# A change to a kernel

A Trainium2 kernel in raw Bass. Each change is traced through the code before it is run; then its result is given, and at the end why.

## The inputs

From the reference program:

~~~python
D_MODEL = 1024
BATCH = 1
SEQ = 256
DEPTH = 1
HEAD_DIM = 64
RWKV_HEADS = 8
RWKV_WIDTH = RWKV_HEADS * HEAD_DIM
ATT_HEADS = 8
ATT_WIDTH = ATT_HEADS * HEAD_DIM
IDX_HEADS = 8
IDX_DIM = 64
DECAY_RANK = 64
AAA_RANK = 64
GATE_RANK = 128
MAX_TOPK = 256
Q_BLOCK = 128
ROPE_THETA = 10000.0
D_FF = ((8 * D_MODEL // 3 + 255) // 256) * 256
NORM_EPS = 1e-6
LNX_EPS = 64e-5
RWKV_COLS = 3 * RWKV_WIDTH + DECAY_RANK + AAA_RANK + GATE_RANK
ATT_COLS = 3 * ATT_WIDTH
IDX_COLS = IDX_HEADS * IDX_DIM + IDX_DIM + IDX_HEADS
GATE_COLS = 2 * D_MODEL
IN_COLS = RWKV_COLS + ATT_COLS + IDX_COLS + GATE_COLS
GDN_HEADS = 8
GDN_DK = 128
GDN_DV = 128
GDN_CONV = 4
GDN_CHUNK = 64
DIL_PATTERN = ((128, 1), (512, 4), (2048, 16))
DIL_HEADS_PER_GROUP = 4
DIL_HD = 128
DIL_BLOCK = 128
N_EXPERTS = 64
TOP_K = 8
N_GROUPS = 8
TOPK_GROUPS = 4
D_EXPERT = 256
D_SHARED = 256
ROUTE_SCALE = 2.5
MOE_TOKEN_BLOCK = 512
EPS = 1e-6
GDN_QK_W = GDN_HEADS * GDN_DK
GDN_V_W = GDN_HEADS * GDN_DV
def setup_inputs(seed=0):
    out = dict(first_inputs(seed))
    for name, value in second_inputs(seed + 1).items():
        if name != "x":
            out[name + "_2"] = value
    return out
def setup_inputs(seed=0):
    import zlib
    import numpy as np
    out = dict(_drawn_inputs(seed))
    spreads = {}
    factors = {'k_k': 4.288,
     'lnx_b': 3.96,
     'g_mix_2': 2.706,
     'gdn_norm_g_2': 3.918,
     'dil_q_norm_g_2': 5.75,
     'dil_k_norm_g_2': 4.901}
    for name, (base, spread) in spreads.items():
        noise = np.random.default_rng([zlib.crc32(name.encode()), seed]).standard_normal(out[name].shape)
        drawn = base * np.exp(spread * noise) if base else spread * noise
        out[name] = __import__('jax').numpy.asarray(drawn.astype(out[name].dtype))
    for name, factor in factors.items():
        out[name] = (out[name] * factor).astype(out[name].dtype)
    return out
~~~

## The kernel

This version passes the check below. Parts that the changes do not touch are left out, as marked.

~~~python
from contextlib import ExitStack
import numpy as np
import concourse.bass as bass
from concourse import mybir
F32 = mybir.dt.float32
F32R = mybir.dt.float32r
ACT = mybir.ActivationFunctionType
ALU = mybir.AluOpType
AX = mybir.AxisListType
P = 128
D = 1024
S = 256
# ... lines 13 to 28 left out
SLOTS = 6
# ... lines 30 to 35 left out
GH = 8
DH = 12
# ... lines 38 to 55 left out
for _name, _rows in (("norm1_g", 8), ("tshift_mu", 14), ("w0", 4), ("a0", 4), ("k_k", 4), ("k_a", 4),
# ... lines 57 to 59 left out
    VROWS[_name] = (sum(r for _, r in VROWS.values()), _rows)
VA = sum(r for _, r in VROWS.values())
# ... lines 62 to 64 left out
def constants():
# ... lines 66 to 71 left out
    parts.append(("before", np.tile((np.arange(8)[None, :] < np.arange(8)[:, None]).reshape(1, 64), (P, 1))))
# ... lines 73 to 84 left out
    for g, (window, step) in enumerate(((128, 1), (512, 4), (2048, 16))):
        gap = s - np.arange(-P, P)[None, :]
        ok = (gap >= 0) & (gap <= window) & (gap % step == 0)
# ... lines 88 to 94 left out
GROUPS_OF_SIGNALS = {
# ... lines 96 to 132 left out
    "act_milestones": [("u_written", 1), ("idx_rows_copied", 1), ("kidx_ready", 1), ("bonus_scaled", 1), ("eg_ready", 1), ("decay_exp", 2), ("d_v_copied", 2), ("shift_copied", 1), ("gain_copied", 1), ("h_copied", 3), ("scores_ready", 1), ("last_h_copied", 1),
# ... lines 134 to 137 left out
IN_GROUP = {name: (group, sum(n for _, n in names[:i]))
# ... lines 139 to 146 left out
def build(nc, fp, out):
    ctx = ExitStack()
    with ctx:
# ... lines 150 to 162 left out
        def reached(name, n):
            return sig(name), n + IN_GROUP.get(name, (name, 0))[1]
# ... lines 165 to 180 left out
        psum = ctx.enter_context(nc.psum_tensor("psum", [P, 8, 512], F32))
        bank = [psum[:, b, :] for b in range(8)]
# ... lines 183 to 203 left out
        evacuated = sig("chunks_evacuated")
# ... lines 205 to 216 left out
        class Stream:
            def __init__(self):
                self.n = self.linear = self.split = 0
            def skip(self, count, linear=True, split=False):
                self.n += count
                self.linear += count * linear
                self.split += count * split
        class Chunk:
            def __init__(self, place, c, j, it):
# ... lines 226 to 230 left out
                self.linear = c + place.linear
                self.parity = (place.linear + j) % 2
# ... lines 233 to 235 left out
        def sweep(eng, place, count, body, linear=True, split=False):
            turns = count // SLOTS
            done = 0
            if turns > 1:
# ... lines 240 to 242 left out
                done = turns * SLOTS
            for j in range(done, count):
                body(Chunk(place, j, j, None))
            place.skip(count, linear, split)
# ... lines 247 to 324 left out
        def load(sp, place, count, source, linear=True):
# ... lines 326 to 333 left out
            sweep(sp, place, count, body, linear)
        def pe_linear_split(pe, place, count, sp_, q):
            def body(at):
                pe.wait_ge(evacuated, at.linear + 1)
                multiply_split(pe, sp_, at, columns_by(sp_, bank[at.parity]), halves_of(q))
            sweep(pe, place, count, body, split=True)
        def evacuate(eng, place, count, write, split, end=True):
            def body(at):
# ... lines 342 to 344 left out
                write(at.c, bank[at.parity].rearrange("p (m t) -> p m t", t=S)).then_inc(evacuated, 1)
            sweep(eng, place, count, body, split=True)
        class Aside:
            def __init__(self, place, first):
                self.place, self.first = place, first
                self.done = 0
# ... lines 351 to 366 left out
            def multiply(self, pe, count):
                for _ in range(count):
                    c, i = divmod(self.done, 2 * KD)
                    at = self.at(c)
                    m, k = divmod(i, KD)
                    xh, xl = aside_input(self.first + c, k)
                    if i == 0:
                        if self.first + c == 8:
                            pe.wait_ge(*reached("input_heads_moved", 16))
                        if self.first + c == 12:
                            pe.wait_ge(*reached("input_rests_moved", 16))
                        pe.wait_ge(hi_made, at.split + 1)
                        pe.wait_ge(lo_ready, at.split + 1)
                        pe.wait_ge(evacuated, at.linear + 2)
                    dst = bank[7][:, m * S:(m + 1) * S]
                    o = k * CH + m * P
                    head = self.heads(c)[:, o:o + P]
                    pe.matmul(dst, head, xh, start=(k == 0), stop=False)
                    pe.matmul(dst, head, xl, start=False, stop=False)
                    last = pe.matmul(dst, ring_r[:, at.slot, o:o + P], xh, start=False, stop=(k == KD - 1))
                    if i == 2 * KD - 1:
                        last.then_inc(multiplied, 1)
                    self.done += 1
            def evacuate(self, act, until, write):
                while self.done < until:
                    at = self.at(self.done)
                    act.wait_ge(multiplied, at.n + 1)
                    write(at.c, bank[7].rearrange("p (m t) -> p m t", t=S)).then_inc(evacuated, 1)
                    self.done += 1
        class FirstAside:
            def __init__(self, place):
                self.place, self.done = Stream(), 0
                self.place.n, self.place.linear = place.n, place.linear
# ... lines 400 to 420 left out
            def copy_modulation(self, act, groups):
                while self.copied < MOD_GROUPS[groups]:
                    c = self.copied
                    group = sum(c >= first for first in MOD_GROUPS) - 1
                    act.wait_ge(multiplied, self.chunk("mod", c).n + 1)
                    act.activation(mod_place(delta, c)[:, group, :], mod_place(bank[6 if group == 1 else 7], c)[:, CH:2 * CH], ACT.Copy).then_inc(sig("mod_copied"), 1)
                    self.copied += 1
            def multiply(self, pe, count):
                for _ in range(count):
                    c, i = divmod(self.done, 2 * KD)
                    at = self.chunk("gate", c)
                    m, k = divmod(i, KD)
                    if i == 0:
                        pe.wait_ge(fill[at.slot], at.filled)
                        pe.wait_ge(evacuated, self.place.linear + c + 1)
                    last = pe.matmul(self.bank(c)[:, m * S:(m + 1) * S], ring[:, at.slot, k * CH + m * P:k * CH + (m + 1) * P],
                                     u[:, k, :], start=(k == 0), stop=(k == KD - 1))
                    if i == 2 * KD - 1:
                        last.then_inc(multiplied, 1)
                    self.done += 1
            def evacuate(self, act, until, write):
                while self.done < until:
                    c = self.done
                    act.wait_ge(multiplied, self.chunk("gate", c).n + 1)
                    write(c, self.bank(c).rearrange("p (m t) -> p m t", t=S)).then_inc(evacuated, 1)
                    self.done += 1
        over = sig("stage_over")
# ... lines 448 to 457 stand in the diff
        tanh_wd, sig_gd, kidx = proj[:, 78, :], proj[:, 79, :], proj[:, 82, :]
        shifted = work[:, 0:4, :].rearrange("p a n -> p (a n)")[:, 0:14 * S].rearrange("p (m t) -> p m t", t=S)
        ar = work[:, 0:2, :].rearrange("p a (x c s t) -> p (a x) c s t", x=2, c=TB, s=2)
        b_til, k_til, e1, e2, e3, cum_prev = w4(2), w4(3), w4(4), w4(5), w4(6), w4(7)
        v_tok = work[:, 8, :].rearrange("p (b n) -> p b n", b=2)
        bk_tok = work[:, 9, :].rearrange("p (c n) -> p c n", c=2)
        pairs_of_heads = [(m, hh) for m in range(RT) for hh in range(2)]
        def of_tile(c, m):
            at = c % 2 * S + m * HD
            return slice(at, at + HD)
        def of_chunk(c):
            return slice(c % 2 * S, c % 2 * S + S)
        CHUNKS = S // HD
        LOG_DECAY = -float(np.exp(-0.5))
        by_block = lambda ap: ap.rearrange("p (c i x t) -> p c i x t", c=TB, i=HEADS, x=2)
        by_group = lambda ap: ap.rearrange("p (c i t) -> p c i t", c=TB, i=HEADS)
        flat_unit = lambda ap: ap.rearrange("p m t -> p (m t)")
        prods_b = by_block(work[:, 4:6, :].rearrange("p a n -> p (a n)"))
        prods_k = by_block(work[:, 6:8, :].rearrange("p a n -> p (a n)"))
        inv, inv_t, upd, levels = (by_group(flat_unit(x)) for x in (kk, cum, sq, a_gate))
        state = halves(k2)[0][:, 0:S].rearrange("p (m n) -> p m n", m=RT)
# ... lines 479 to 486 left out
        w_idx = small[:, 24:40].rearrange("p (b n) -> p b n", b=TB)
        stat = small[:, 48:64]
        stat2 = small[:, 64:80]
        def heads4(ap):
            return ap.rearrange("p (h t) -> p h t", t=P)
        def flat_pair(ap):
            return ap.rearrange("p h n -> p (h n)")
        def spread(ap, n):
            return ap.rearrange("p (o t) -> p o t", o=1).to_broadcast([P, n, ap.shape[1]])
        GATES_FIRST = 2
        FIRST_ORDER = (13, 14) + tuple(range(13))
        FIRST = [(c * CH, 2 * c) for c in FIRST_ORDER] + [(GATE0 + c * CH, T_GATE + 2 * c) for c in range(GATES_FIRST)]
        MOD_GROUPS = (0, 3, 6, 10, 14, 18, 22, 24)
        MODS_LEVELS = (0, 0, 3, 5, 0)
        FILL_SOLVED = (("mods", 4), ("gates", 6), ("gates", 5), ("mods", 4))
        FILL_STATE = (("mods", 4), ("gates", 5), ("mods", 4), ("gates", 5))
        GATES_ATT = (11, 10, 8, 14, 6, 16, 10)
        of_kind = lambda kind, first, end: tuple((kind, i) for i in range(first, end))
        ASIDE_ORDER = (of_kind("mod", 0, 14) + of_kind("gate", 0, 1) + of_kind("mod", 14, 18) + of_kind("gate", 1, 2) + of_kind("mod", 18, 22)
                       + of_kind("gate", 2, 4) + of_kind("mod", 22, 24) + of_kind("gate", 4, 6))
        DIL_CHUNKS = 3 * DH * P // CH
# ... lines 508 to 520 stand in the diff
        BLOCK_SIGNALS = {"blocks_begun": 2, "blocks_turned": 2, "blocks_copied": 2, "block_first_masked": 2, "block_masked": 8, "block_upd_made": 10,
                         "block_upd_copied": 10, "block_step": 18, "block_updated": 18}
        SIDES = (slice(0, HD), slice(HD, P))
        class BlockSolver:
            def __init__(self, run, inv, inv_t, upd, levels, m_t, masked):
                self.inv, self.inv_t, self.upd, self.levels, self.m_t = inv, inv_t, upd, levels, m_t
                self.run, self.masked = run, masked
            def at(self, name, n):
                return reached(name, n + self.run * BLOCK_SIGNALS[name])
            def product(self, pe, dst, lhs, rhs, i, here, there):
                return pe.matmul(dst[there, i * HD:(i + 1) * HD], lhs[here, i, :], rhs[here, i, :], start=True, stop=True)
            def products_across(self, pe, dst, lhs, rhs):
                for i in range(HEADS):
                    for be in range(2):
                        last = self.product(pe, dst, lhs, rhs, i, SIDES[be], SIDES[1 - be])
                return last
            def steps(self, pe, g, lv):
                for i in range(HEADS):
                    for be in range(2):
                        if lv < 4:
                            of_inv = self.product(pe, bank[2 + g], self.inv_t[:, g], self.upd[:, g], i, SIDES[1 - be], SIDES[be])
                        of_inv_t = self.product(pe, bank[4 + g], self.upd[:, g], self.inv_t[:, g], i, SIDES[1 - be], SIDES[1 - be])
# ... lines 543 to 692 left out
        NORMED = GH + 2 * DH
# ... lines 694 to 763 left out
        def conv_chunk(dve, at):
            c = at.c
            acc = w4(conv_units[c // 2])[:, 2 * (c % 2):2 * (c % 2) + 2, :]
            dve.wait_ge(evacuated, at.linear + 3)
            for back in range(1, 4):
                for m in range(2):
                    tile, step = 2 * c + m, 6 * c + 2 * (back - 1) + m
                    if back > 1:
                        dve.wait_ge(*reached("conv_step", step - 1))
# ... lines 773 to 807 left out
        def act_out(act, place, o, chunks, early=0, gates=False, finished=None, followed=True, behind=None):
# ... lines 809 to 841 left out
        def dve_out(dve, place, o, chunks, first_gated, write, early=0, gates=False, finished=None, behind=None):
# ... lines 843 to 850 left out
            for c in range(chunks):
# ... lines 852 to 859 left out
                if i < 0:
                    first_gated(c, at(c)).then_inc(evacuated, 1)
                elif i < 2:
# ... lines 863 to 865 left out
                    dve.tensor_tensor(merge_tmp, src, proj[:, o.gate + 4 * i:o.gate + 4 * i + 4, :], ALU.mult).then_inc(evacuated, 1)
                    dve.wait_ge(evacuated, at(c).linear + 3)
# ... lines 868 to 870 left out
                else:
                    write(c - (chunks - 4), at(c)).then_inc(evacuated, 1)
# ... lines 873 to 877 left out
        def mix_two(pe, o, one, two):
            by_half = [[columns_by(o.mix, bank[2 * at.parity])[half * KD:(half + 1) * KD] for half in range(2)] for at in (one, two)]
            pe.wait_ge(evacuated, one.linear + 1)
# ... lines 881 to 885 left out
            pe.wait_ge(evacuated, two.linear + 1)
# ... lines 887 to 896 left out
        def pe_out(pe, place, o, first_tiles, chunks, finished=None):
            for c in range(chunks):
# ... lines 899 to 908 left out
                pe.wait_ge(evacuated, at.linear + 1)
# ... lines 910 to 937 left out
        def row_of_head(i):
            return 32 * (i % 4) + i // 4
# ... lines 940 to 943 left out
        def spread_norm(pe, dst, row):
            return pe.matmul(dst, pair_r[:, row:row + 1].to_broadcast([P, P]), norm_both, start=True, stop=True)
# ... lines 946 to 1029 left out
        def _(sp):
# ... lines 1031 to 1053 left out
            for first, count in ((2, 6), (8, 7), (15, 2)):
                load_first(first, count)
                if first == 2:
                    sp.wait_ge(*reached("kidx_ready", 1))
                    sp.wait_ge(evacuated, 2 + 2)
                    exchange_halves(0, 2)
                if first == 8:
                    sp.wait_ge(evacuated, 2 + 11)
                    sp.wait_ge(*reached("roped", 1))
                    exchange_halves(2, 3)
            for r, (kind, i) in enumerate(ASIDE_ORDER):
# ... lines 1065 to 1067 left out
                load(sp, place, 1, columns(w, CH, at_col), linear=kind == "gate")
                if r == 2:
                    sp.wait_ge(evacuated, 2 + 13)
# ... lines 1071 to 1076 left out
            load(sp, place, 2 * (DFF // CH), lambda at: pair_source[at.j % 2](at), linear=False)
            load(sp, place, DFF // (2 * P), rows(fp["w_ffn_out"], 2), linear=False)
# ... lines 1079 to 1148 left out
        def _(pool):
            st = Stages(pool)
# ... lines 1151 to 1164 left out
            pool.wait_ge(evacuated, 2 + 2)
            rope(0, 2, 8)
            st.end()
            st.end()
# ... lines 1169 to 1173 left out
            st.end()
# ... lines 1175 to 1178 left out
            st.end()
# ... lines 1180 to 1183 left out
            st.end()
            st.end()
            st.end()
# ... lines 1187 to 1198 left out
            st.end()
        @block.scalar
        def _(act):
            st = Stages(act)
            place = Stream()
            act.drain().then_inc(evacuated, 2)
# ... lines 1205 to 1236 left out
            for j, (_, tile) in enumerate(FIRST):
# ... lines 1238 to 1246 left out
                act.activation(proj[:, tile:tile + 2, :], bank[at.parity].rearrange("p (m t) -> p m t", t=S), ACT.Copy if j < 15 else ACT.Sigmoid) \
                   .then_inc(evacuated, 1)
# ... lines 1249 to 1260 left out
            st.end()
# ... lines 1262 to 1288 left out
            st.end()
# ... lines 1290 to 1343 left out
            act.wait_ge(evacuated, place.linear + 3)
# ... lines 1345 to 1361 left out
            st.end()
            place.skip(8 - GATES_FIRST)
            def head_of_pair(i, at):
                act.wait_ge(evacuated, at.linear + 3)
# ... lines 1366 to 1384 left out
            sweep(act, place, 2 * (DFF // CH) - 2, head_and_gate, linear=False, split=True)
            sweep(act, place, DFF // (2 * P) - 1, lambda at: split_free.head(act, at.after()), linear=False, split=True)
# ... lines 1387 to 1406 left out
            behind.n, behind.linear, behind.split = place.n + PROJ_2, place.linear + PROJ_2, place.split + PROJ_2
            aside = Aside(behind, 0)
            copy_to = lambda base, func: lambda c, src: act.activation(proj[:, bass.ds(c * 2 + base, 2), :], src, func)
            for c in range(PROJ_2):
# ... lines 1411 to 1417 left out
                if c < QKV_2:
# ... lines 1419 to 1421 left out
                    copy_to(0, ACT.Copy)(c, src).then_inc(evacuated, 1)
                elif c < 16:
                    copy_to(0, ACT.Silu)(c, src).then_inc(evacuated, 1)
                else:
                    copy_to(T_DQ, ACT.Copy)(c - 16, src).then_inc(evacuated, 1)
# ... lines 1427 to 1463 left out
            act.activation(eg.rearrange("p (b h) t -> p b (h t)", b=4), psum[:, 2:6, 0:384], ACT.Exp).then_inc(sig("eg_ready"), 1)
            act.wait_ge(*reached("eg_ready", 1))
# ... lines 1466 to 1468 left out
            st.end()
# ... lines 1470 to 1474 left out
            g_solver.act(act, lambda lv: evacuate_dilated(DIL_FRONT + DIL_LEVEL * (lv + 1)))
# ... lines 1476 to 1487 left out
                   .then_inc(sig("g_out_copied"), 1)
            place.skip(DIL_CHUNKS - CONV_ASIDE, split=True)
            st.end()
            for i in QUADS_ACT:
                act.activation(w4(SQUARED[i]), head_quads[i], ACT.Square).then_inc(sig("head_squared"), 1)
            act.activation(small[:, 250:251], const("ones")[:, 0:1], ACT.Sqrt)
            aside = Aside(place, 8)
            evacuate_gates = lambda n: aside.evacuate(act, n // (2 * KD), copy_to(T_GATE2, ACT.Copy))
            def copy_values(c):
                act.wait_ge(*reached("d_v_turned", c + 1))
                if c == 0:
                    act.wait_ge(*reached("head_sums", 1))
                act.activation(dv_tok[:, c].rearrange("p h n -> p (h n)"), psum[:, 2:5, :].rearrange("p b n -> p (b n)"), ACT.Copy) \
                   .then_inc(sig("d_v_copied"), 1)
            act.wait_ge(*reached("head_var", 1))
            act.activation(norm_rows, norm_rows, ACT.Sqrt).then_inc(sig("head_root"), 1)
            aside.head(act, 1)
            copy_values(0)
            evacuate_gates(GATES_NORM + 4 * GATES_PAIR)
            aside.head(act, 2)
            copy_values(1)
# ... lines 1509 to 1516 stand in the diff
                act.wait_ge(*reached("d_max_ready", i + 1))
                if i >= 2:
                    act.wait_ge(*reached("d_probs_turned", i - 1))
                act.activation(d_probs[i % 2][:, :, 0:n], d_logits[i % 2][:, :, 0:n], ACT.Exp, bias=d_max[:, at:at + 1],
                               accum_out=d_sum[:, at:at + 1]).then_inc(sig("d_probs_made"), 1)
                if i in HEADS_AT_EXP:
                    aside.head(act, HEADS_AT_EXP[i])
                evacuate_gates(gates_before(i, 1))
                act.wait_ge(*reached("d_probs_turned", i + 1))
                if i:
                    act.wait_ge(*reached("d_mixed", i))
                act.activation(d_probs_t[:, :, 0:n], psum[:, 4:6, :].rearrange("p b n -> p (b n)")[:, 0:768].rearrange("p (g n) -> p g n", g=3)[:, :, 0:n],
                               ACT.Copy).then_inc(sig("d_probs_t_ready"), 1)
                if i in HEADS_AT_TURNED:
                    aside.head(act, HEADS_AT_TURNED[i])
                if i in INPUTS_AT_TURNED:
                    act.activation(out_2.first.xh[i - 5], out_2.pieces[i - 5], ACT.Copy).then_inc(sig("input_heads"), 1)
                evacuate_gates(gates_before(i, 2))
                if slot_ == 3:
                    act.wait_ge(*reached("d_turned", b + 1))
                    act.activation(y_dil[:, :, b * P:(b + 1) * P], heads4(bank[6]), ACT.Copy).then_inc(sig("y_dil_ready"), 1)
            place.skip(8, split=True)
            st.end()
# ... lines 1540 to 1572 left out
            def copy_step(dst, src, step):
                for kk in range(2):
                    k = 2 * step + kk
# ... lines 1576 to 1598 left out
            for step in range(4):
                act.wait_ge(*reached("blocks_filled", step + 1))
                copy_step(in_blocks[0], first_fill[step], step)
# ... lines 1602 to 1612 left out
            def copy_filled(half, step):
                if half.fills:
                    act.wait_ge(*reached("blocks_filled", half.q * 4 + (5 + step)))
                    copy_step(in_blocks[1 - half.odd], bank[4], step)
# ... lines 1617 to 1684 left out
            st.end()
        @block.vector
        def _(dve):
            st = Stages(dve)
# ... lines 1689 to 1739 left out
            def rope_cos(i, chunk):
                t, turned, tmp = ROPES[i]
                dve.wait_ge(evacuated, 2 + chunk)
# ... lines 1743 to 1752 left out
            for j in range(len(FIRST)):
# ... lines 1754 to 1762 left out
                if j in (9, 10):
                    dve.wait_ge(evacuated, 2 + 9)
# ... lines 1765 to 1790 left out
            st.end()
# ... lines 1792 to 1823 left out
            st.end()
# ... lines 1825 to 1880 left out
            st.end()
# ... lines 1882 to 1937 left out
            sweep(dve, place, 2 * (DFF // CH) - 2, rest_and_pair, linear=False, split=True)
            sweep(dve, place, DFF // (2 * P) - 1, lambda at: split_free.rest(dve, at.after()), linear=False, split=True)
# ... lines 1940 to 2016 left out
            aside = Aside(place, 0)
# ... lines 2018 to 2026 left out
            st.end()
# ... lines 2028 to 2041 left out
            dve.wait_ge(*reached("eg_ready", 1))
# ... lines 2043 to 2056 left out
                    made = psum[:, 4:6, :].rearrange("p b (h n) -> p (b h) n", n=P)
                    if c:
                        dve.wait_ge(*reached("g_state_decayed", c))
                        dve.tensor_tensor(g_state, g_decayed, made, ALU.add).then_inc(sig("g_state_ready"), 1)
                    else:
                        dve.tensor_copy(g_state, made).then_inc(sig("g_state_ready"), 1)
                    aside.rest(dve, 2 * c + 3)
            def square(i):
                dve.tensor_tensor(w4(SQUARED[i]), head_quads[i], head_quads[i], ALU.mult).then_inc(sig("head_squared_dve"), 1)
            for i in QUADS_DVE[:2]:
                square(i)
            place.skip(DIL_CHUNKS - CONV_ASIDE, split=True)
            aside = Aside(place, 8)
            st.end()
            for i in QUADS_DVE[2:]:
                square(i)
            dve.wait_ge(*reached("head_sums", 1))
            pick_pairs(dve)
            dve.tensor_scalar(norm_rows, bank[0][:, 0:S], 1.0 / P, 1e-6, ALU.mult, ALU.add).then_inc(sig("head_var"), 1)
            dve.wait_ge(*reached("head_root", 1))
            link(dve.reciprocal(norm_rows, norm_rows))
            both_of_norms(dve, link).then_inc(sig("head_inverse"), 1)
# ... lines 2079 to 2085 stand in the diff
                    dve.wait_ge(*reached("head_normed", i + 1))
                    gate = y_gdn[:, 2 * i:2 * i + 2, :]
                    dve.tensor_tensor(gate, pair, gate, ALU.mult)
                if i in (4, 10):
                    aside.rest(dve, 2 + i // 10)
            st.end()
            for i, (b, slot_) in enumerate(dil_items):
                n = (b + 1) * P
                at = slot_ + 4 * b
                mask = dil_masks[:, :, P * (1 - b):2 * P]
                dve.wait_ge(*reached("d_scored", i + 1))
                if i >= 2:
                    dve.wait_ge(*reached("d_probs_made", i - 1))
                src = psum[:, 2 * (i % 2):2 * (i % 2) + 2, :].rearrange("p b n -> p (b n)")[:, 0:768].rearrange("p (g n) -> p g n", g=3)[:, :, 0:n]
                dve.scalar_tensor_tensor(out=d_logits[i % 2][:, :, 0:n], in0=src, scalar=float(P) ** -0.5, in1=mask, op0=ALU.mult, op1=ALU.add) \
                   .then_inc(sig("d_logits_ready"), 1)
                dve.wait_ge(*reached("d_logits_ready", i + 1))
                link(dve.tensor_reduce(d_max[:, at:at + 1], d_logits[i % 2][:, :, 0:n], AX.XY, ALU.max))
                dve.tensor_scalar(d_max[:, at:at + 1], d_max[:, at:at + 1], -1.0, None, ALU.mult).then_inc(sig("d_max_ready"), 1)
                if i in RESTS_AT_MAX:
                    aside.rest(dve, RESTS_AT_MAX[i])
                if i == 7:
# ... lines 2108 to 2120 left out
            st.end()
# ... lines 2122 to 2356 left out
            st.end()
        @block.tensor
        def _(pe):
            st = Stages(pe)
# ... lines 2361 to 2375 left out
            pe.wait_ge(evacuated, at.linear + 1)
# ... lines 2377 to 2405 left out
            for j in range(1, len(FIRST)):
                at = Chunk(place, j, j, None)
                pe.wait_ge(evacuated, at.linear + 1)
# ... lines 2409 to 2427 left out
            st.end()
# ... lines 2429 to 2465 left out
            st.end()
# ... lines 2467 to 2513 left out
            def fill_in(kind, count):
                if kind == "mods":
                    aside.modulate(pe, count)
                else:
                    aside.multiply(pe, count)
# ... lines 2519 to 2579 left out
            pe.wait_ge(evacuated, place.linear + 3)
# ... lines 2581 to 2599 left out
                    last = pe.transpose(bank[7][:, m * P:(m + 1) * P], att_tok[:, m * P:(m + 1) * P], ident)
                last.then_inc(sig("att_turned"), 1)
            aside.multiply(pe, GATES_ATT[0])
            pe.wait_ge(*reached("row_max", 1))
            turn_y(0)
            pe.wait_ge(*reached("att_v_copied", 2))
            aside.multiply(pe, GATES_ATT[1])
            turn_y(1)
            pe.wait_ge(*reached("row_max", 2))
            turn_probs(0)
            aside.modulate(pe, KD)
            mix_values(0)
            aside.multiply(pe, GATES_ATT[2])
            pe.wait_ge(*reached("mod_copied", MOD_GROUPS[6]))
            turn_mix(0)
            aside.multiply(pe, GATES_ATT[3])
            pe.wait_ge(*reached("y_affine", 2 * RT))
            turn_probs(1)
            pe.wait_ge(*reached("y_att_copied", 1))
            aside.modulate(pe, KD)
            aside.multiply(pe, GATES_ATT[4])
            mix_values(1)
# ... lines 2622 to 2630 stand in the diff
                                     ident[0:97, :].rearrange("p (q n) -> p q n", n=32)[:, :, 0], start=True, stop=True)
                return last
            def sum_of_pair(i):
                pe.wait_ge(*reached("squares_act_1", i + 1))
                for k in (2 * i, 2 * i + 1):
                    last = pe.matmul(bank[7][:, 0:S], const("ones"), squares[:, k, :], start=(k == 0), stop=(k == KD - 1))
                return last
            def behind_chunk(i):
                if i == -4:
                    turn_mods(0, 10)
                if i == -2:
                    turn_mods(10, 2 * (len(MOD_GROUPS) - 1)).then_inc(sig("mods_turned"), 1)
                if i >= 0:
                    sum_of_pair(i)
            pe_out(pe, place, out_1, 4, 8, finished=behind_chunk)
            pe.wait_ge(*reached("pair_evacuated", 2))
            multiply_split(pe, split_free, Chunk(place, 0, 0, None), columns_by(split_free, bank[1]), [INPUTS_BEFORE["ffn"] + i + 1 for i in range(4)])
            sum_of_pair(3).then_inc(sig("square_sum_1"), 1)
            multiply_split(pe, split_free, Chunk(place, 1, 1, None), columns_by(split_free, bank[3]))
            pe.wait_ge(evacuated, 2 + place.linear)
            place.skip(2, False, True)
            def gate_up(at):
                pe.wait_ge(*reached("pair_evacuated", at.pair * 2 + 4))
                multiply_split(pe, split_free, at, columns_by(split_free, bank[(at.j // 2 + 2) % 3 * 2 + at.j % 2]))
            sweep(pe, place, 2 * (DFF // CH) - 2, gate_up, linear=False, split=True)
# ... lines 2656 to 2660 left out
            sweep(pe, place, DFF // (2 * P) - 1, down, linear=False, split=True)
# ... lines 2662 to 2685 left out
            def spread_pair(i):
                for kind in range(3):
                    if i:
                        pe.wait_ge(*reached("spread_used", 4 * (i - 1) + (2 if kind == 0 else 4)))
                    for hh in range(2):
                        hd = 2 * i + hh
                        dst = bank[3 + kind][:, hh * S:(hh + 1) * S]
                        if kind < 2:
                            last = spread_norm(pe, dst, row_of_key(kind, hd))
# ... lines 2695 to 2703 left out
            for c in range(PROJ_2):
                at = Chunk(place, c, c, None)
                pe.wait_ge(evacuated, at.linear + 1)
# ... lines 2707 to 2740 left out
                            for par in range(2):
                                last = pe.matmul(bank[2][SIDES[par ^ crossed], first + at:first + at + GH // 2], rows_, ident[0:GH, par:GH:2], start=True, stop=True)
                    last.then_inc(sig("rows_turned"), 1)
                    pe.wait_ge(*reached("conv_done", 6))
                    turn_values(0)
                if c in (16, 18, 20, 22):
                    if c == 16:
                        pe.wait_ge(*reached("qk_scaled", 1))
                    spread_pair(c // 2 - 8)
                if c == 19:
                    pe.wait_ge(*reached("vb_ready", 1))
                    turn_values(1)
            place.skip(PROJ_2, split=True)
            pe.wait_ge(*reached("vb_ready", 2))
            pe.wait_ge(*reached("keys_ready", 1))
            for hd in range(GH):
                last = row_to_all(pe, bank[2 + hd // 2][:, hd % 2 * 192:hd % 2 * 192 + 192], gc_rows[:, HD:S], hd, GH)
            last.then_inc(sig("gc_all_spread"), 1)
            pe.wait_ge(evacuated, place.linear + 2)
            for c in range(CHUNKS - 1):
                for hd in range(GH):
# ... lines 2762 to 2769 stand in the diff
                        side, g, i = system_of(hd, 2 * ch + be)
# ... lines 2771 to 2776 stand in the diff
                        tok = ch * P + HD * be
                        last = pe.matmul(bank[2 * ch + be][SIDES[hd % 2], hd // 2 * P:(hd // 2 + 1) * P], proj[:, T_GK + hd, tok:tok + HD],
                                         kq[:, hd, ch, :, HD * be:HD * be + HD], start=True, stop=True)
                last.then_inc(sig("g_prods_made"), 1)
# ... lines 2781 to 2786 stand in the diff
            for c in range(CHUNKS):
                ch, part = c // 2, SIDES[c % 2]
                of_head = lambda b, hd: bank[b][:, hd // 2 * P:(hd // 2 + 1) * P]
                out_of = lambda hd: bank[hd % 2][:, hd // 2 * HD:(hd // 2 + 1) * HD]
                here, there = lambda hd: SIDES[hd % 2], lambda hd: SIDES[1 - hd % 2]
                right = g_right if c else vb_tok[:, 0, 0:GH // 2, :]
                if c:
                    pe.wait_ge(*reached("g_state_ready", c))
                    for hd in range(GH):
                        last = pe.matmul(of_head(3, hd)[there(hd)], kq[:, hd, ch, 0, part], state_of(hd), start=True, stop=True)
                    last.then_inc(sig("g_carried"), 1)
                    pe.wait_ge(*reached("g_out_copied", c))
                    for hd in range(GH):
                        pe.matmul(out_of(hd), state_of(hd), kq[:, hd, ch, 1, part], start=(hd < 2), stop=False, skip_group_check=True)
                    aside.multiply(pe, DIL_CARRIED[c])
                    pe.wait_ge(*reached("g_right", c))
                for hd in range(GH):
                    _, g, i = system_of(hd, c)
                    last = pe.matmul(of_head(2, hd)[here(hd)], g_inv_t[there(hd), g, i, :], right[there(hd), hd // 2, :], start=True, stop=True)
                last.then_inc(sig("g_solved"), 1)
                aside.multiply(pe, DIL_SOLVED[c])
                pe.wait_ge(*reached("g_new_copied", c + 1))
                if c < CHUNKS - 1:
                    for hd in range(GH):
                        _, g, i = system_of(hd, c)
                        last = pe.matmul(of_head(4 + hd % 2, hd), kd_tok[here(hd), g, i, :], g_new[here(hd), hd // 2, :], start=True, stop=True)
                    last.then_inc(sig("g_state_made"), 1)
                for hd in range(GH):
                    _, g, i = system_of(hd, c)
                    last = pe.matmul(out_of(hd), g_new[here(hd), hd // 2, :], g_prods[here(hd), g, i, 1, :], start=(c == 0 and hd < 2), stop=(hd >= GH - 2),
                                     skip_group_check=True)
# ... lines 2818 to 2829 stand in the diff
                    pe.wait_ge(*reached("head_squared", QUADS_ACT.index(quad) + 1))
                else:
                    pe.wait_ge(*reached("head_squared_dve", QUADS_DVE.index(quad) + 1))
                for j in range(4):
                    last = pe.matmul(bank[0][32 * j:32 * j + 32, 0:S], const("pick")[:, 31 - quad:63 - quad], w4(SQUARED[quad])[:, j, :],
                                     start=(quad == QUADS_SUMMED[0]), stop=(quad == QUADS_SUMMED[-1]))
            last.then_inc(sig("head_sums"), 1)
# ... lines 2837 to 2852 stand in the diff
                    pe.wait_ge(*reached("d_logits_ready", i - 1))
                for g in range(3):
                    hd = 4 * g + slot_
                    last = pe.matmul(bank[2 * (i % 2) + g // 2][:, g % 2 * S:g % 2 * S + (b + 1) * P], proj[:, T_DQ + hd, b * P:(b + 1) * P],
                                     proj[:, T_DK + hd, 0:(b + 1) * P], start=True, stop=True)
                last.then_inc(sig("d_scored"), 1)
            def route_shift(first, end):
                for k in range(first, end):
                    last = pe.matmul(bank[1][:, 0:EXPERTS], shift_2[:, k:k + 1].to_broadcast([P, P]), router[:, k, :], start=(k == 0), stop=(k == KD - 1))
                if end == KD:
                    last.then_inc(sig("shift_routed"), 1)
            dil_scores(0)
# ... lines 2865 to 2871 stand in the diff
                for g in range(3):
                    for kb in range(b + 1):
                        last = pe.transpose(bank[4 + g // 2][:, g % 2 * S + kb * P:g % 2 * S + (kb + 1) * P], d_probs[i % 2][:, g, kb * P:(kb + 1) * P], ident)
                last.then_inc(sig("d_probs_turned"), 1)
                aside.multiply(pe, GATES_ITEM[2 * i + 1])
                if i == len(dil_items) - 1:
                    pe.wait_ge(*reached("router_loaded", 32))
                    pe.wait_ge(*reached("d_logits_ready", i))
                    route_shift(0, 4)
                pe.wait_ge(*reached("d_probs_t_ready", i + 1))
                if b and slot_ == 0:
                    pe.wait_ge(*reached("y_dil_ready", b))
                for g in range(3):
                    for kb in range(b + 1):
                        last = pe.matmul(bank[6][:, slot_ * P:(slot_ + 1) * P], d_probs_t[:, g, kb * P:(kb + 1) * P], dv_tok[:, kb, 4 * g + slot_, :],
                                         start=(g == 0 and kb == 0), stop=(g == 2 and kb == b))
# ... lines 2888 to 2901 stand in the diff
            def turned_pair(i, b):
                return bank[4 + i % 2 * 2 + b][:, i // 2 * S:(i // 2 + 1) * S]
            h_written = [Chunk(place, 6 + i, 6 + i, None).linear + 3 for i in range(4)]
            def pair_behind(i):
                if i == -4:
                    pe.wait_ge(*reached("shift_copied", 1))
                if i < 0:
                    return
                if i == 0:
                    pe.wait_ge(*reached("gain_copied", 1))
                    pe.wait_ge(*reached("router_scaled", 1))
                if i >= 2:
                    pe.wait_ge(*reached("h_copied", i - 1))
                pe.wait_ge(evacuated, h_written[i])
                for b in range(TB):
                    for kk in range(2):
                        last = pe.transpose(turned_pair(i, b)[:, kk * P:(kk + 1) * P], h[:, 2 * i + kk, b * P:(b + 1) * P], ident)
                last.then_inc(sig("h_turned"), 1)
                for kk in range(2):
                    last = pe.matmul(bank[1][kk * EXPERTS:(kk + 1) * EXPERTS, 0:S], router_scaled[:, 2 * i + kk, :], h[:, 2 * i + kk, :], start=(i == 0), stop=(i == 3),
                                     skip_group_check=True)
                if i == 3:
# ... lines 2924 to 3008 left out
            def fill_blocks(step, dst):
                for kk in range(2):
                    for i, (piece, b) in enumerate(((u_heads, 0), (u_rests, 0), (u_heads, 1), (u_rests, 1))):
                        last = pe.matmul(dst[:, kk * S:(kk + 1) * S], piece[:, b, 2 * step + kk, :], chosen[:, b].rearrange("p i n -> p (i n)"),
# ... lines 3013 to 3093 left out
            def fill(half, step):
                if half.fills:
                    if step == 0:
                        pe.wait_ge(*reached("blocks_chosen", half.q + 2))
                        pe.wait_ge(*reached("back_ready", 2 * (half.q + 1)))
                    else:
                        pe.wait_ge(*reached("blocks_copied_in", half.q * 4 + (4 + step)))
                    fill_blocks(step, bank[4])
            pe.wait_ge(*reached("blocks_chosen", 1))
            for step in range(4):
                fill_blocks(step, first_fill[step])
# ... lines 3105 to 3145 left out
            st.end()
# ... lines 3147 to 3157 left out
~~~

## The check

Each version is built for the chip and then run in the instruction-level simulator with its race detector on. The run must end, and the outputs must be finite and agree with the reference within bounds. A version can fail by a data race, a semaphore race, a deadlock, NaN or inf, wrong values, a read of memory that it has not written, or a refusal by the build. The simulator fills memory that was never written with NaN and refuses most reads of bytes that still belong to an earlier tile. The race detector takes semaphore waits and drains, with what follows from them, as order. Queue order serves between TensorE's matmuls and transposes, except in the row-tile case below; on another engine it does not order a compute instruction's write after an earlier compute instruction's read, whatever the distance. It also counts as data races, when nothing orders them, two engines on one PSUM bank and 32-partition quadrant, reads included; two matmuls from different row tiles of one tiling mode into one bank and quadrant; and two Pool instructions in which different Q7 cores both read or both write the same 16 partitions, the cores being counted from each operand's start partition. A wait on an engine's compute instruction covers its earlier compute instructions. Most reads of SBUF or PSUM bytes last written under another tensor's name are refused, padding included.

## Change 1, to the kernel above

~~~diff
--- before.py
+++ after.py
@@ -448,10 +448,14 @@
         class Stages:
             def __init__(self, eng):
                 self.eng, self.n = eng, 0
-            def end(self):
+            def leave(self):
                 self.n += 1
                 self.eng.drain().then_inc(over, 1)
+            def enter(self):
                 self.eng.wait_ge(over, 4 * self.n)
+            def end(self):
+                self.leave()
+                self.enter()
         squares = work[:, 0:2, :].rearrange("p a (k t) -> p (a k) t", t=S)
         block = ctx.enter_context(nc.Block())
         decay_log, a_gate, g_gate, kk, k2, bonus, sq, cum = (unit(i) for i in range(8))
@@ -508,13 +512,14 @@
         CONV_ASIDE = 10
         PROJ_2 = 16 + CONV_ASIDE
         QKV_2 = 12
-        DIL_FRONT, DIL_LEVEL = 12, 2
-        DIL_CARRIED, DIL_SOLVED, DIL_STATE = (0, 6, 6, 6), (10, 10, 10, 10), (16, 16, 16, 0)
+        DIL_FRONT, DIL_LEVEL, DIL_LAST = 12, 2, 3
+        DIL_CARRIED, DIL_SOLVED, DIL_STATE = (0, 6, 6, 6), (7, 10, 10, 10), (16, 16, 16, 0)
+        SPREAD_BANKS, GATES_TURN = (0, 1, 5, 6), 2
         GATES_NORM, GATES_PAIR, GATES_ITEM = 16, 2, (5, 5, 6) * 5 + (0,)
         HEADS_AT_EXP, HEADS_AT_TURNED, RESTS_AT_MAX, INPUTS_AT_TURNED = {0: 4, 3: 6}, {1: 5, 4: 7}, {1: 4, 3: 5, 6: 7}, (5, 6)
         SQUARED, QUADS_ACT, QUADS_DVE, QUADS_SUMMED = (0, 1, 4, 9, 2, 3, 5, 6), (0, 4, 5), (2, 3, 1, 6, 7), (2, 3, 0, 1, 4, 6, 5, 7)
         def dil_before(step, part):
-            done = DIL_FRONT + 5 * DIL_LEVEL + sum(DIL_CARRIED[:step] + DIL_SOLVED[:step] + DIL_STATE[:step])
+            done = DIL_FRONT + 5 * DIL_LEVEL + DIL_LAST + sum(DIL_CARRIED[:step] + DIL_SOLVED[:step] + DIL_STATE[:step])
             return done + sum((DIL_CARRIED[step], DIL_SOLVED[step], DIL_STATE[step])[:part])
         def gates_before(item, part):
             return GATES_NORM + 16 * GATES_PAIR + sum(GATES_ITEM[:2 * item + part])
@@ -1509,8 +1514,8 @@
             evacuate_gates(GATES_NORM + 8 * GATES_PAIR)
             aside.head(act, 3)
             act.activation(small[:, 250:251], const("ones")[:, 0:1], ACT.Exp)
+            st.end()
             evacuate_gates(GATES_NORM + 16 * GATES_PAIR)
-            st.end()
             for i, (b, slot_) in enumerate(dil_items):
                 n = (b + 1) * P
                 at = slot_ + 4 * b
@@ -2079,7 +2084,7 @@
             aside.rest(dve, 1)
             for i, pair in enumerate(head_pairs):
                 dve.wait_ge(*reached("head_spread", i + 1))
-                inverse = bank[i % 2].rearrange("p (m t) -> p m t", t=S)
+                inverse = bank[SPREAD_BANKS[i % 4]].rearrange("p (m t) -> p m t", t=S)
                 gain = v("gdn_norm_g_2" if i < GH // 2 else "dil_q_norm_g_2" if i < (GH + DH) // 2 else "dil_k_norm_g_2")
                 dve.scalar_tensor_tensor(out=pair, in0=pair, scalar=gain, in1=inverse, op0=ALU.mult, op1=ALU.mult).then_inc(sig("head_normed"), 1)
                 if i < GH // 2:
@@ -2622,9 +2627,10 @@
             aside.multiply(pe, GATES_ATT[5])
             pe.wait_ge(*reached("mod_copied", MOD_GROUPS[7]))
             turn_mix(1)
-            st.end()
+            st.leave()
             place.skip(8 - GATES_FIRST)
             aside.multiply(pe, GATES_ATT[6])
+            st.enter()
             def turn_mods(first, end):
                 for i in range(first, end):
                     last = pe.matmul(bank[6][:, 4 * i:4 * i + 4], mod_rows[:, i // 2, i % 2 * P:(i % 2 + 1) * P],
@@ -2762,8 +2768,7 @@
                     last = pe.matmul(bank[(6, 7, 0)[c]][SIDES[hd % 2], hd // 2 * P:(hd // 2 + 1) * P], proj[:, T_GK + hd, HD * c:HD * c + HD], ident, start=True, stop=True)
                 if c:
                     last.then_inc(sig("gk_turned"), 1)
-            st.end()
-            aside = Aside(place, 0)
+            pe.wait_ge(*reached("eg_ready", 1))
             for ch in range(TB):
                 for be in range(2):
                     for hd in range(GH):
@@ -2771,6 +2776,8 @@
                         last = pe.matmul(bank[4 + g][SIDES[side], i * HD:(i + 1) * HD], ident[0:GH, hd:hd + 1].to_broadcast([GH, HD]),
                                          gc_rows[:, ch * P + HD * be:ch * P + HD * (be + 1)], start=True, stop=True)
                 last.then_inc(sig("gc_spread"), 1)
+            st.end()
+            aside = Aside(place, 0)
             for ch in range(TB):
                 for be in range(2):
                     for hd in range(GH):
@@ -2781,6 +2788,7 @@
             aside.multiply(pe, DIL_FRONT)
             state_of = lambda hd: g_state[:, hd % 2 * (GH // 2) + hd // 2, :]
             g_solver.pe(pe, lambda lv: aside.multiply(pe, DIL_LEVEL if lv >= 0 else 0))
+            aside.multiply(pe, DIL_LAST)
             pe.wait_ge(*g_solver.at("block_updated", 18))
             pe.wait_ge(*reached("kq_decayed", 1))
             pe.wait_ge(*reached("vb_ready", 1))
@@ -2818,12 +2826,14 @@
                 last.then_inc(sig("g_out_made"), 1)
                 aside.multiply(pe, DIL_STATE[c])
             place.skip(DIL_CHUNKS - CONV_ASIDE, split=True)
-            st.end()
+            st.leave()
             def turn_dilated(c):
                 for hd in range(DH):
                     last = pe.transpose(bank[2 + hd // 4][:, hd % 4 * P:(hd % 4 + 1) * P], proj[:, T_DV + hd, c * P:(c + 1) * P], ident)
                 last.then_inc(sig("d_v_turned"), 1)
+            pe.wait_ge(evacuated, place.linear + 2)
             turn_dilated(0)
+            st.enter()
             aside = Aside(place, 8)
             for quad in QUADS_SUMMED:
                 if quad in QUADS_ACT:
@@ -2837,16 +2847,19 @@
             aside.multiply(pe, GATES_NORM)
             pe.wait_ge(*reached("head_inverse", 1))
             for i in range(NORMED // 2):
-                if i >= 2:
-                    pe.wait_ge(*reached("head_normed", i - 1))
+                if i >= 4:
+                    pe.wait_ge(*reached("head_normed", i - 3))
                 for hh in range(2):
-                    last = spread_norm(pe, bank[i % 2][:, hh * S:(hh + 1) * S], row_of_head(2 * i + hh))
+                    last = spread_norm(pe, bank[SPREAD_BANKS[i % 4]][:, hh * S:(hh + 1) * S], row_of_head(2 * i + hh))
                 last.then_inc(sig("head_spread"), 1)
                 if i == 4:
                     pe.wait_ge(*reached("d_v_copied", 1))
                     turn_dilated(1)
-                aside.multiply(pe, GATES_PAIR)
-            st.end()
+                if i < NORMED // 2 - 1:
+                    aside.multiply(pe, GATES_PAIR)
+            st.leave()
+            aside.multiply(pe, GATES_PAIR)
+            st.enter()
             def dil_scores(i):
                 b, slot_ = dil_items[i]
                 if i >= 2:
@@ -2865,7 +2878,7 @@
             for i, (b, slot_) in enumerate(dil_items):
                 if i + 1 < len(dil_items):
                     dil_scores(i + 1)
-                aside.multiply(pe, GATES_ITEM[2 * i])
+                aside.multiply(pe, GATES_ITEM[2 * i] - (GATES_TURN if i == 4 else 0))
                 pe.wait_ge(*reached("d_probs_made", i + 1))
                 if i:
                     pe.wait_ge(*reached("d_probs_t_ready", i))
@@ -2888,14 +2901,18 @@
                 last.then_inc(sig("d_mixed"), 1)
                 if i == len(dil_items) - 1:
                     route_shift(4, KD)
+                if i == 3:
+                    aside.multiply(pe, GATES_TURN)
                 if slot_ == 3:
                     pe.wait_ge(*reached("d_scaled", b + 1))
                     for m in range(4):
                         last = pe.transpose(bank[6][:, m * P:(m + 1) * P], d_tok[:, m * P:(m + 1) * P], ident)
                     last.then_inc(sig("d_turned"), 1)
             place.skip(8, split=True)
-            st.end()
+            st.leave()
             for k in range(KD):
+                if k == 4:
+                    st.enter()
                 last = pe.matmul(bank[5 + k // 4][:, k % 4 * P:(k % 4 + 1) * P], mods[:, 5 * KD + k:5 * KD + k + 1].to_broadcast([P, P]), ident,
                                  start=True, stop=True)
             last.then_inc(sig("gain_spread"), 1)
~~~

### Trace

1. The hunks in order.
- `Stages`: `end` splits into `leave` (count, drain, inc `over`) and `enter` (wait `4 * self.n`).
- Constants: `DIL_LAST` 3, first `DIL_SOLVED` 10 to 7, `SPREAD_BANKS` (0,1,5,6), `GATES_TURN` 2, and `dil_before`.
- ACT: `st.end()` moves above the third gate evacuation (bank 7, `evacuated`).
- DVE: the norm reads use `SPREAD_BANKS[i % 4]`.
- PE, attention end: ten gate matmuls move between leave and enter.
- PE: `gc_spread` (banks 4, 5) moves ahead of a stage end, behind `eg_ready`.
- PE: three matmuls are added after the solver.
- PE: `turn_dilated(0)` (banks 2 to 4) moves ahead of the enter, behind `evacuated`.
- PE: norm spreads rotate over four banks, and the last pair's gates follow leave.
- PE: two gate matmuls move from item 4 to item 3.
- PE: half of the gain spread (bank 5) precedes the enter.

2. Stage counter. Can `over >= 4*n` be met by a wrong increment? Four engines use `Stages`: Pool, ACT, DVE and PE. Each adds its n+1st increment only after its own wait for 4n, because every printed `leave` is followed by `enter` before the next `leave`. In the last hunk the enter sits at k = 4 of 8, so it is executed once. The increment rides on a drain, and the Trainium skill's PSUM page makes a drain a completion signal. The value 4n therefore still means all four left.

3. Attention end. The gate counts are 6+5+5+5 = 21 in the fills and 11+10+8+14+6+16+10 = 75, hence 96 = 6 chunks of 16. The moved ten are numbers 86 to 95, inside chunk 5 (80 to 95), so no `i == 0` wait is involved. Does the target bank now collide with a tail read? Matmuls 80 to 85 had already written that bank before `turn_mix(1)`, in the same stage. `turn_mix` fills all of bank 7, so the gate bank cannot be bank 7 without losing those sums. `self.bank` itself is left out. The writes still precede ACT's read through `multiplied`. The other engines could already run beside these ten in the earlier version, because the ten followed PE's increment there too. The new overlap is only with the old stage's tail, on a bank already being written.

4. `gc_spread`. It writes `bank[4 + g]`. Before it, banks 2 to 5 held the `gc_all_spread` result, read by `ACT.Exp` over `psum[:, 2:6, 0:384]`, which increments `eg_ready`. The new `pe.wait_ge(*reached("eg_ready", 1))` covers that read and ACT's earlier ones. Can it deadlock? `gc_all_spread` and `gk_turned` are both signalled earlier on PE, and PE's leave comes after, while `eg_ready` precedes ACT's own end. No printed cycle exists. DVE's printed `eg_ready` wait comes after its stage end. A hidden DVE read of banks 4 or 5 just before its end, or in ACT's lines 1466 to 1468, cannot be excluded; those lines are left out.

5. The `gc_spread` operands: `gc_rows` columns 0 to 255, where `gc_all_spread` used 64 to 255. Is 0 to 63 written by then? The writer is left out; `gc_rows` is already read in this stage and `eg_ready` comes later still. K is 8 rows at partition 0 as in `row_to_all`, so the row tile is the same. The following `g_prods` writes go to banks `2*ch+be`, 0 to 3, after the enter; banks 4 and 5 keep the spread for DVE. Aside construction has no instruction, and its place is unchanged.

6. Added matmuls. Front 12, levels 10, last 3, carried 18, solved 37, state 48: total 128 = 8 chunks, as before (12+10+18+40+48). At the new point the count goes 22 to 25, inside chunk 1 (16 to 31). `dil_before(0, 0)` becomes 25, and 25//16 = 22//16 = 1. After solved[0] it is 32 in both versions. ACT never asks for a chunk earlier than PE finishes it in these sums.

7. `turn_dilated(0)` before enter. Banks 2, 3 and 4 have tail readers. Bank 2: the last solve is c=3, and PE waits for `g_new_copied` 4. Bank 3: last carried at c=3, and PE waits for `g_right` 3. Bank 4: last state product at c=2, and PE waits for `g_state_ready` 3 at c=3. All three are PE waits before this point, so row-tile order is closed as well. Banks 0 and 1, still being copied out, are untouched.

8. Its source is `proj[:, T_DV + hd, ...]`, written by ACT evacuations. `evacuated` starts at 2 from the drain, so after `place.skip(8)` the value `place.linear + 2` means every chunk evacuated. ACT does them before its end and PE has issued all 128 matmuls, so the wait ends. ACT reads banks 2 to 4 only after `d_v_turned` 1, in the next stage.

9. Norm rotation. i = 0..3 use banks 0, 1, 5, 6; i = 4 returns to bank 0 and waits `head_normed` 1; i = 15 uses bank 6 and waits 12, pair 11's read. That is `i - 3` for pair i-4. The DVE index is identical. Bank 0's sum is read before `head_inverse`, which PE awaits. Banks 5 and 6 were last used in earlier stages, ended by all. `turn_dilated(1)` uses 2 to 4 and the gates bank 7, so no overlap appears. DVE finishes the reads before its end, and `dil_scores(0)` follows PE's enter.

10. Split last pair and ACT's move. PE reaches 16+30 = 46, leaves, issues 46 and 47, then enters. ACT drains and waits for PE's leave, which precedes those two; PE's enter needs ACT's leave, which precedes the evacuation. No circle. ACT then waits `multiplied` and copies bank 7. PE's chunk 3 waits `evacuated >= at.linear + 2`, all three evacuated, before rewriting bank 7. The gate tiles are of the region that later items also fill in this stage.

11. Item shift. `GATES_ITEM[8]` is 6, so item 4 issues 4. After item 3 the count is 48+42 = 90; the two bring 92, and four more give 96, chunk 5's end, where `gates_before(4, 1)` is 96. No chunk begins inside the moved pair, so no new wait occurs.

12. Gain spread. k = 0..3 writes bank 5. Its last reader is ACT's `d_probs_t` copy, awaited by PE as `d_probs_t_ready` 8. Bank 6, still read for `y_dil`, is reached only at k = 4 after `enter`. `mods` was completed stages earlier. This closes.

13. Weighing. All counts agree, and each early PSUM write has a wait for its printed reader. The riskiest new access is the `gc_spread` write to banks 4 and 5, closed by `pe.wait_ge(*reached("eg_ready", 1))`, with a residue in hidden tail reads. The second is `turn_dilated(0)`, closed by `g_new_copied`, `g_right`, `g_state_ready` and `evacuated`. The forecast is a pass; if it fails, a PSUM race at `gc_spread` is likeliest.

Verdict before the run: it passes the check (chance of passing: 83 in 100).

### Result

The version passed the check. It also gave the right result on a Trainium2 chip.

## Why change 1 passed

A near version failed with a data race:

~~~text
PsumBankConflict: PSUM bank conflict (core 0): PE WRITE(psum) and the earlier Activation READ(psum) both use PSUM bank 4, partitions 0-31, and nothing orders them: the earlier instruction is Activation instruction #371 and engine PE is only synchronized with Activation instructions through #370.
Prior Instruction I-4555 : ACT Activation wait:S[pe_milestones]>=10 out=[dt.float32@proj_set:[[21504, 128], [1, 1536]]] in=[dt.float32@psum_set+1024:[[4096, 128], [512, 4], [1, 384]], 0, 1, 0] func=ActivationFunctionType.Exp  update:S[act_milestones]++1
[cut]
~~~

From that version to this one:

~~~diff
--- before.py
+++ after.py
@@ -2769,4 +2769,5 @@
                 if c:
                     last.then_inc(sig("gk_turned"), 1)
+            pe.wait_ge(*reached("eg_ready", 1))
             for ch in range(TB):
                 for be in range(2):
~~~

The risky move puts the `gc_spread` matmuls into `bank[4 + g]` before PE's stage end. Just before, `gc_all_spread` filled `bank[2 + hd // 2]`, banks 2 to 5. ACT reads all four with `act.activation(eg.rearrange(...), psum[:, 2:6, 0:384], ACT.Exp).then_inc(sig("eg_ready"), 1)`. In the kernel before the change, PE's `st.end()` before the matmuls ordered this read ahead of the write, since ACT's drain had to arrive. The change moves that end behind them and puts `pe.wait_ge(*reached("eg_ready", 1))` in its place.

The near version differs only by lacking that wait. Its message names Activation #371, an Exp with input offset 1024 and pattern `[512, 4], [1, 384]`: four banks from bank 2, the `eg` read. PE was synchronized only through #370, one instruction short. The PE writer's own text is cut; it is likely the first `gc_spread` matmul into bank 4, because nothing else differs.

The deciding rule is in the message and in the Trainium skill's PSUM page: two engines on one bank and 32-partition quadrant need an order, reads included. The wait also keeps the values that Exp still needs. No cycle arises, because PE signals `gc_all_spread` and `gk_turned` before it waits, and ACT signals `eg_ready` before its own `st.end()`.

The trace in hindsight. The forecast was right. Step 4 decided it: it named the Exp over banks 2 to 5, the early write and the wait that covers it, and step 13 ranked this access as the riskiest. The recount agrees: 21 + 75 = 96, 128 matmuls in 8 chunks, 46 of 48 before the leave, 90 after item 3.

Steps 3, 4 and 5 touched left-out lines: `self.bank`, possible tail reads of banks 4 and 5, the writer of `gc_rows` and the body of `row_to_all`. The pass settles these doubts for the checker, and the correct chip result agrees with it.

To carry over. When PSUM writes move ahead of a stage barrier, list each other engine's last read of those banks and find a wait on the signal of that read, or of a later compute instruction or drain of its engine; being synchronized through the instruction just before it is not enough.
